# A change to a kernel

A Trainium2 kernel in raw Bass. Each change is traced through the code before it is run; then its result is given, and at the end why.

## The inputs

From the reference program:

~~~python
D_MODEL = 4096
BATCH = 1
SEQ = 256
DEPTH = 1
CHUNK = 64
Q_BLOCK = 128
HEAD_DIM = 128
ATTN_WIDTH = D_MODEL // 2
ATTN_HEADS = ATTN_WIDTH // HEAD_DIM
RNN_WIDTH = D_MODEL // 2
RNN_BLOCKS = 16
RNN_BLOCK_DIM = RNN_WIDTH // RNN_BLOCKS
CONV_W = 4
RG_C = 8.0
N_BRANCH = 2
EPS = 1e-6
IN_SPLITS = (ATTN_WIDTH, ATTN_WIDTH, ATTN_WIDTH, ATTN_WIDTH, ATTN_HEADS, RNN_WIDTH, RNN_WIDTH)
IN_COLS = sum(IN_SPLITS)
kernel_name = "hybrid_fox_rglru_gated_merge"
_drawn_inputs = setup_inputs
def setup_inputs(seed: int = 0) -> dict:
    key = jax.random.key(seed)
    ks = jax.random.split(key, 24)
    D = D_MODEL
    f32 = jnp.float32
    nrm = lambda k, shape, s: jax.random.normal(k, shape, f32) * s
    x = nrm(ks[0], (BATCH, SEQ, D), 1.0)
    c = nrm(ks[1], (BATCH, D), 1.0)
    w_ada = nrm(ks[2], (D, 3 * D), 0.5 * D ** -0.5)
    b_ada = nrm(ks[3], (3 * D,), 0.02)
    norm_w = 1.0 + nrm(ks[4], (D,), 0.02)
    w_in = nrm(ks[5], (D, IN_COLS), D ** -0.5)
    b_f = 3.0 + nrm(ks[6], (ATTN_HEADS,), 0.5)
    q_norm_w = 1.0 + nrm(ks[7], (HEAD_DIM,), 0.02)
    k_norm_w = 1.0 + nrm(ks[8], (HEAD_DIM,), 0.02)
    conv_w = nrm(ks[9], (CONV_W, RNN_WIDTH), CONV_W ** -0.5)
    conv_b = nrm(ks[10], (RNN_WIDTH,), 0.02)
    w_rg_a = nrm(ks[11], (RNN_BLOCKS, RNN_BLOCK_DIM, RNN_BLOCK_DIM), RNN_BLOCK_DIM ** -0.5)
    b_rg_a = nrm(ks[12], (RNN_WIDTH,), 0.02)
    w_rg_x = nrm(ks[13], (RNN_BLOCKS, RNN_BLOCK_DIM, RNN_BLOCK_DIM), RNN_BLOCK_DIM ** -0.5)
    b_rg_x = nrm(ks[14], (RNN_WIDTH,), 0.02)
    a_base = jax.random.uniform(ks[15], (RNN_WIDTH,), f32, 0.9, 0.999)
    sig_l = a_base ** (1.0 / RG_C)
    lru_lambda = jnp.log(sig_l) - jnp.log1p(-sig_l)
    w_br_attn = nrm(ks[16], (ATTN_WIDTH, D), ATTN_WIDTH ** -0.5)
    w_br_rnn = nrm(ks[17], (RNN_WIDTH, D), RNN_WIDTH ** -0.5)
    w_gate = nrm(ks[18], (D, N_BRANCH * D), D ** -0.5)
    b_gate = nrm(ks[19], (N_BRANCH * D,), 0.02)
    w_out = nrm(ks[20], (D, D), D ** -0.5)
    return {"x": x, "c": c, "w_ada": w_ada, "b_ada": b_ada, "norm_w": norm_w,
            "w_in": w_in, "b_f": b_f, "q_norm_w": q_norm_w, "k_norm_w": k_norm_w,
            "conv_w": conv_w, "conv_b": conv_b, "w_rg_a": w_rg_a, "b_rg_a": b_rg_a,
            "w_rg_x": w_rg_x, "b_rg_x": b_rg_x, "lru_lambda": lru_lambda,
            "w_br_attn": w_br_attn, "w_br_rnn": w_br_rnn, "w_gate": w_gate,
            "b_gate": b_gate, "w_out": w_out}
def setup_inputs(seed=0):
    import zlib
    import numpy as np
    out = dict(_drawn_inputs(seed))
    spreads = {}
    factors = {'b_ada': 3.884,
     'norm_w': 8.0,
     'b_f': 6.715,
     'q_norm_w': 8.0,
     'k_norm_w': 8.0,
     'conv_b': 6.569,
     'w_rg_a': 2.871,
     'b_rg_a': 64.0,
     'b_rg_x': 41.322,
     'b_gate': 21.846}
    for name, (base, spread) in spreads.items():
        noise = np.random.default_rng([zlib.crc32(name.encode()), seed]).standard_normal(out[name].shape)
        drawn = base * np.exp(spread * noise) if base else spread * noise
        out[name] = __import__('jax').numpy.asarray(drawn.astype(out[name].dtype))
    for name, factor in factors.items():
        out[name] = (out[name] * factor).astype(out[name].dtype)
    return out
~~~

## The kernel

This version passes the check below. Parts that the changes do not touch are left out, as marked.

~~~python
from contextlib import ExitStack
import concourse.bass as bass
from concourse import mybir
F32 = mybir.dt.float32
F32R = mybir.dt.float32r
ALU = mybir.AluOpType
ACT = mybir.ActivationFunctionType
AX = mybir.AxisListType
P = 128
D = 4096
SEQ = 256
NT = SEQ // P
KT = D // P
HEADS = 16
# ... lines 15 to 18 left out
CW = 512
UK = 2
BPJ = CW // P
LAND = 4
PARTS = 2
ACCS = 2
CH = D // CW
GU = D // (UK * P)
RU = WIDTH // (UK * P)
XR_COL = 4 * WIDTH + HEADS
K_BLK, V_BLK, ZA_BLK, XR_BLK, ZR_BLK = 16, 32, 48, 64, 80
# ... lines 30 to 40 left out
BY_PE, JOINED = 3, 12
WARM = 28
RING = 3
EARLY_SLOT = 0, 1, 2, 8, 9, 10, 11, 12, 13, 14
EARLY = len(EARLY_SLOT)
# ... lines 46 to 52 left out
    (tiles, units), (later_tiles, later_units) = ADA_PACE
# ... lines 54 to 64 left out
RING_COUNT = []
for i in range(TILES):
    before = RING_COUNT[i - RING] if i >= EARLY + RING else 0
# ... lines 68 to 100 left out
KINDS = [("za", ZA_BLK, 3 * WIDTH), ("q", 0, 0), ("k", K_BLK, WIDTH), ("v", V_BLK, 2 * WIDTH),
         ("zr", ZR_BLK, XR_COL + WIDTH), ("xr", XR_BLK, XR_COL)]
COLUMNS = {}
for place, job in enumerate(ENDING):
    kind, blk0, col0 = KINDS[place // 4]
    COLUMNS[job] = (kind, place % 4, blk0 + place % 4 * BPJ, col0 + place % 4 * CW)
JOBS = []
UNITS = []
def add_job(kind, index, units, k0):
    JOBS.append((kind, index, len(UNITS), units, k0))
    for i in range(units):
        UNITS.append((len(JOBS) - 1, k0 + i))
# ... lines 113 to 115 left out
for cc in range(CH):
    add_job("ga", cc, GU, 0)
    add_job("ba", cc, RU, 0)
N_R = len(UNITS)
for cc in range(CH):
# ... lines 121 to 130 stand in the diff
THIRD_END = group_last(GROUPS - 1)
ACC_OF, PRIOR = [], []
for j, (kind, index, u0, units, _) in enumerate(JOBS):
    free = [a for a in range(ACCS + 1) if a < ACCS or kind == "w" and u0 + units <= THIRD_END]
# ... lines 135 to 140 stand in the diff
    if kind != "w" or index[1] or index[2] or u0 + units > THIRD_END:
        return False
    return ACC_OF[j] < ACCS
SEEDED = [j for j in range(len(JOBS)) if seeded(j)]
FREED = []
by_act = by_dve = 0
for kind, index, *_ in JOBS:
# ... lines 148 to 153 stand in the diff
FINAL = {}
for j, (kind, index, *_) in enumerate(JOBS):
    if kind == "w" and index[2]:
        FINAL[COLUMNS[index[0]][:2]] = j
def is_silu(j):
    kind, index, *_ = JOBS[j]
# ... lines 160 to 166 stand in the diff
N_F = group_at(GROUPS - 1, READY) + 1
STATS_AT, n_stats, stat_u = {}, 0, 0
for what, blk0 in (("q", 0), ("k", K_BLK)):
# ... lines 170 to 195 left out
MT_AT = {N_O - RU + 1 + 2 * k: k for k in range(CH)}
# ... lines 197 to 202 left out
        self.eng, self.sem, self.n = eng, sem, 0
        self.last = None
    def did(self, instruction, sem=None, value=None):
        if sem is None:
            self.n += 1
            instruction.then_inc(self.sem, 1)
            self.last = (self.sem, self.n)
        else:
            instruction.then_inc(sem, 1)
            self.last = (sem, value)
    def sync(self):
        if self.last is not None:
            self.eng.wait_ge(*self.last)
def build(nc, x, c, w_ada, b_ada, norm_w, w_in, b_f, q_norm_w, k_norm_w, conv_w, conv_b,
# ... lines 217 to 219 left out
    with ctx:
# ... lines 221 to 226 left out
        def at(name, shape, dt, offset):
            return nc.alloc_sbuf_tensor_at(name, shape, dt, offset=offset)
        def psum(name, shape):
            return ctx.enter_context(nc.psum_tensor(name, shape, F32))
        def sem(name):
            return ctx.enter_context(nc.semaphore(name))
        K = 1024
# ... lines 234 to 236 left out
        r_scr = region(12 * K)
        h_hi = at("h_hi", [P, KT, NT, P], F32R, r_hi)
        h_lo = at("h_lo", [P, KT, NT, P], F32R, r_lo)
# ... lines 240 to 247 left out
        blk = lambda b: r_store + b * K
        x_full = at("x_full", [P, NT, D], F32, blk(0))
        ada_first = at("ada_first", [P, FIRST_TILES, 2, 2, CHANNELS], F32, blk(32))
        ya_hi = at("ya_hi", [P, HEADS, NT, P], F32R, blk(0))
        ya_lo = at("ya_lo", [P, HEADS, NT, P], F32R, blk(K_BLK))
        yr_hi = at("yr_hi", [P, BLOCKS, NT, P], F32R, blk(XR_BLK))
        yr_lo = at("yr_lo", [P, BLOCKS, NT, P], F32R, blk(ZR_BLK))
# ... lines 255 to 261 stand in the diff
        raw1 = at("raw1", [P, P], F32, r_wlo)
        raw2 = at("raw2", [P, P], F32, r_wlo + 512)
        ident = at("ident", [P, P], F32, region(512))
# ... lines 265 to 308 left out
        wrg_hi = at("wrg_hi", [P, 2, P], F32R, r_scr + 7 * K)
        wrg_lo = at("wrg_lo", [P, 2, P], F32R, r_scr + 8 * K)
        bx = at("bx", [P, SEQ], F32, r_scr + 10 * K)
        hh = at("hh", [P, SEQ], F32, r_scr + 11 * K)
# ... lines 313 to 319 stand in the diff
        ps_d = psum("ps_d", [P, 512])
        bank4 = ps_t[:, 0].rearrange("p a b c -> p (a b c)")
        bank5 = ps_t[:, 1].rearrange("p a b c -> p (a b c)")
        tq = bank4.rearrange("p (a b) -> p a b", a=4)
# ... lines 324 to 329 left out
        accs = [ps_acc[:, 0], ps_acc[:, 1], ps_t[:].rearrange("p a b c d -> p a (b c d)")]
        turned_bank = lambda i: ps_acc[:, i // NT % ACCS, i % NT].rearrange("p (k t d) -> p k t d", k=2, t=NT)
        first_columns = lambda s, kk: (ps_c, ps_d)[kk][:, s * P:(s + 1) * P]
        landed = [sem(f"landed{i}") for i in range(LAND)]
# ... lines 334 to 336 left out
        hi_rdy, hi_used = sem("hi_rdy"), sem("hi_used")
        split_done, unit_done = sem("split_done"), sem("unit_done")
        acc_free, acc_copied = sem("acc_free"), sem("acc_copied")
# ... lines 340 to 373 left out
                                                sem("ones_rdy"))
        rsum, rg_rdy, rbias_in = sem("rsum"), sem("rg_rdy"), sem("rbias_in")
# ... lines 376 to 382 stand in the diff
        w_in_v, w_gate_v, w_out_v = rows(w_in), rows(w_gate), rows(w_out)
        w_ba_v, w_br_v = rows(w_br_attn), rows(w_br_rnn)
        ada_v = w_ada.rearrange("(p t) (s n) -> p t s n", t=ADA_T, s=3)
        x_v = x.rearrange("b (t p) n -> p (b t) n", p=P)
        y_v = y.rearrange("b (t p) n -> p (b t) n", p=P)
        def weights(n):
# ... lines 389 to 396 stand in the diff
        block = ctx.enter_context(nc.Block())
        @block.gpsimd
# ... lines 399 to 422 left out
        def _(sp_):
# ... lines 424 to 431 left out
            def load_ada(i):
                g = tile_group(i)
                rows, c0, c1 = 2 // SIZES[g], FROM_UNIT[g] * CHANNELS, FROM_UNIT[g + 1] * CHANNELS
                if i < EARLY:
                    slot = EARLY_SLOT[i]
                    sp_.wait_ge(ada_used, first_rows(2 * slot + 2))
                    dst, landed_sem = ada_first[:, slot].rearrange("p t s n -> p (t s n)"), ada_first_in[slot]
                else:
                    b = i - EARLY
                    if b >= RING:
                        sp_.wait_ge(ada_used, ADA_DONE[i - RING])
                    if i == TILE_AT[GROUPS - 1]:
                        sp_.wait_ge(colsum, GROUPS)
                    dst, landed_sem = ada_ring[:, b % RING].rearrange("p a n -> p (a n)"), ada_in[b % RING]
# ... lines 446 to 451 stand in the diff
                load_first(a)
            ada_at = {}
            for i in range(TILES):
                ada_at.setdefault(ada_pace(i), []).append(i)
            b_gate_v = b_gate.rearrange("(a n) -> a n", a=1)
            b_ada_v = b_ada.rearrange("(a n) -> a n", a=1)
            for n in range(N_ALL):
# ... lines 459 to 461 left out
                if n == N_F:
                    sp_.wait_ge(ada_used, group_done(GROUPS - 1))
                    sp_.dma_start(wf[:], w_in_v[:, :, 4 * WIDTH:XR_COL]).then_inc(wf_in, 16)
                if n == N_F + 22:
                    sp_.wait_ge(f_sum, 1)
# ... lines 467 to 481 left out
                if N_A <= n < N_O:
                    g, u = divmod(n - N_A, GU + RU)
                    if u == (GU if g == 0 else 6):
# ... lines 485 to 488 left out
                        else:
                            sp_.wait_ge(gate_used, g - CH)
# ... lines 491 to 493 left out
                if n == N_R + 4:
                    sp_.wait_ge(unit_done, N_R)
                if n in RES_AT:
                    q, t = RES_AT[n]
                    i = q * RES_TILES + t
                    if i >= RES_SLOTS:
                        sp_.wait_ge(res_used, i - RES_SLOTS + 1)
                    sp_.dma_start(res_land[:, i % RES_SLOTS], ada_v[:, t, 2, q * 2 * CW:(q + 1) * 2 * CW]
                                  ).then_inc(res_in[i % RES_SLOTS], 16)
                if N_R <= n < N_O and (n - N_R) % (2 * (GU + RU)) == 8:
                    q = (n - N_R) // (2 * (GU + RU))
# ... lines 505 to 535 stand in the diff
                act.activation(w_hi[:, n % PARTS], land[:, n % LAND], ACT.Copy).then_inc(hi_rdy, 1)
            def scale_x(i):
                for t in range(NT):
                    part = x_full[:, t, i * 1024:(i + 1) * 1024]
                    act.activation(part, part, ACT.Copy, scale=rstd[:, t:t + 1]).then_inc(xs_rdy, 1)
            def take_xt(i):
                act.wait_ge(xt_t, i + 1)
                act.activation(xt[:, 2 * i:2 * i + 2], turned_bank(i), ACT.Copy).then_inc(xt_rdy, 1)
            def round_sums(g):
                act.wait_ge(ada_used, group_done(g))
                act.activation(acc_hi[g][:], acc[g][:], ACT.Copy).then_inc(sums_hi, 1)
# ... lines 547 to 622 left out
            def rg_step(off, n):
# ... lines 624 to 650 left out
                if off == RG_EVERY + 7:
                    act.wait_ge(hh_rdy, n + 1)
                    act.activation(yr_hi[:, n].rearrange("p t d -> p (t d)"), hh[:], ACT.Copy).then_inc(yr_h, 1)
            def mt_round(k):
                act.wait_ge(mt_t, k + 1)
                act.activation(h_hi[:, k * BPJ:(k + 1) * BPJ], mt_ps, ACT.Copy).then_inc(mt_h, 1)
            def seed(j):
                index = JOBS[j][1]
                prior = FREED[[i for i in range(j) if JOBS[i][0] == "w" and JOBS[i][1][0] == index[0]][-1]]
                act.wait_ge(freed_sem[prior[0]], prior[1])
                emptied = FREED[PRIOR[j]]
                act.wait_ge(freed_sem[emptied[0]], emptied[1])
# ... lines 663 to 671 stand in the diff
                j = UNITS[n - PARTS][0]
                if n - PARTS == last_unit(j) and FREED[j][0] == "act":
                    act.wait_ge(unit_done, n - PARTS + 1)
# ... lines 675 to 722 left out
                if N_A <= n < N_O + 3:
                    g, u = divmod(n - N_A, GU + RU)
                    if u == GU + 2:
                        act.wait_ge(acc_free, FREED[N_W_JOBS + 2 * g][1])
                        act.activation(gate[:], gate[:], ACT.Sigmoid).then_inc(gate_rdy, 1)
                if n + 2 in RSUM_AT:
                    q = RSUM_AT.index(n + 2)
                    act.wait_ge(res_used, (q + 1) * RES_TILES)
                    if q:
                        act.wait_ge(rsum, q)
# ... lines 733 to 738 stand in the diff
            def lo(n):
                dve.wait_ge(hi_rdy, n + 1)
                if n >= PARTS:
# ... lines 742 to 753 stand in the diff
                else:
                    dve.wait_ge(ada_used, done)
                    ins = dve.scalar_tensor_tensor(sums, src, cvec[:, t:t + 1], sums, ALU.mult, ALU.add)
                ins.then_inc(ada_used, 1)
            def ada_first_tile(a):
                dve.wait_ge(ada_first_in[a], 32 if a < FIRST_TILES - 1 else 16)
                flat = [sums[:].rearrange("p s n -> p (s n)") for sums in acc_first]
                for r in range(2):
                    t = 2 * a + r
                    sums, done = (flat[r], first_rows(t) - 1) if a <= JOINED else (flat[0], first_rows(t))
# ... lines 764 to 902 left out
            def empty(j):
# ... lines 904 to 906 left out
                if kind == "w":
# ... lines 908 to 911 left out
                    before = FREED[jobs[-1]]
                    dve.wait_ge(freed_sem[before[0]], before[1])
                    if is_silu(j):
                        dve.tensor_tensor(view, view, part, ALU.add).then_inc(z_sum, 1)
                    else:
                        dve.tensor_tensor(part, view, part, ALU.add).then_inc(acc_free, 1)
                if kind in ("ga", "gr"):
                    g = index + (CH if kind == "gr" else 0)
                    dve.wait_ge(bias_in, g * 32 + 32)
                    dve.tensor_tensor(gate[:], sums, gate[:], ALU.add).then_inc(acc_free, 1)
                if kind == "ba":
                    dve.wait_ge(gate_rdy, index + 1)
                    dve.tensor_tensor(merged[:, index], sums, gate[:], ALU.mult).then_inc(acc_free, 1)
                if kind == "br":
                    dve.wait_ge(gate_rdy, CH + index + 1)
# ... lines 927 to 942 stand in the diff
                dve.tensor_tensor(part, accs[ACC_OF[j]].rearrange("p t (b d) -> p b t d", d=P), part,
                                  ALU.mult).then_inc(acc_free, 1)
# ... lines 945 to 1009 left out
            def rg_step(off, n):
# ... lines 1011 to 1046 left out
                if off == RG_EVERY + 8:
                    dve.wait_ge(yr_h, n + 1)
                    dve.tensor_tensor(yr_lo[:, n].rearrange("p t d -> p (t d)"), hh[:],
                                      yr_hi[:, n].rearrange("p t d -> p (t d)").bitcast(F32),
                                      ALU.subtract).then_inc(yr_rdy, 1)
            def res_sum(q, t):
# ... lines 1053 to 1055 left out
                if t == 0:
# ... lines 1057 to 1060 left out
                    ins = dve.tensor_scalar(racc[:], src, cvec[:, 0:1], None, ALU.mult)
                else:
                    dve.wait_ge(res_used, i)
                    ins = dve.scalar_tensor_tensor(racc[:], src, cvec[:, t:t + 1], racc[:], ALU.mult, ALU.add)
                ins.then_inc(res_used, 1)
            def mt_lo(k):
                dve.wait_ge(mt_h, k + 1)
                dve.tensor_tensor(h_lo[:, k * BPJ:(k + 1) * BPJ], mt_ps,
                                  h_hi[:, k * BPJ:(k + 1) * BPJ].bitcast(F32), ALU.subtract).then_inc(mt_rdy, 1)
            ada_at = {}
            for i in range(TILES):
                ada_at.setdefault(ada_use(i), []).append(i)
            n_silu = 0
            for n in range(N_ALL):
                soon = [j for j in EMPTY_AT.get(n, []) if j + 1 < len(JOBS) and JOBS[j + 1][3] <= 2 and n > THIRD_END]
                for j in soon:
# ... lines 1077 to 1084 stand in the diff
                        if len(ada_at[n]) > 1:
                            ada(i, 1)
                for j in EMPTY_AT.get(n, []):
# ... lines 1088 to 1132 left out
                if n - 2 in RSUM_AT:
                    q = RSUM_AT.index(n - 2)
                    dve.wait_ge(rsum, q + 1)
                    dve.wait_ge(rbias_in, q * 16 + 16)
                    for i, bank in enumerate((ps_c, ps_d)):
                        dve.tensor_tensor(res_gate[:, 2 * q + i], bank[:], res_gate[:, 2 * q + i], ALU.add
# ... lines 1139 to 1150 stand in the diff
                j, k = UNITS[n]
                parts = {"ba": (ya_hi, ya_lo), "br": (yr_hi, yr_lo)}.get(JOBS[j][0], (h_hi, h_lo))
                return [lambda kk, t, part=part: part[:, k * UK + kk, t] for part in parts]
            def unit(n):
                j, k = UNITS[n]
                l_hi, l_lo = left(n)
# ... lines 1157 to 1164 stand in the diff
                pe.wait_ge(hi_rdy, n + 1)
                if n == N_ALL - 1:
                    last_unit_by_rows(sums, l_hi, l_lo, n)
                    return
                if n == 0:
# ... lines 1170 to 1177 left out
                    low = [(kk, t) for kk in range(UK) for t in range(NT)]
                    for kk, t in low[:-1]:
                        pe.matmul(sums[:, t], l_hi(kk, t), w_lo[:, 0, kk], start=False, stop=False)
                    for kk in range(UK):
                        pe.wait_ge(h_rdy, kk + 1)
                        for t in range(NT):
                            ins = pe.matmul(sums[:, t], l_lo(kk, t), w_hi[:, 0, kk], start=False,
                                            stop=last and (kk, t) == (UK - 1, 0))
                    ins.then_inc(hi_used, 1)
                    kk, t = low[-1]
                    pe.matmul(sums[:, t], l_hi(kk, t), w_lo[:, 0, kk], start=False, stop=last).then_inc(unit_done, 1)
                    return
                for kk in range(UK):
                    for t in range(NT):
                        pe.matmul(sums[:, t], l_hi(kk, t), w_hi[:, n % PARTS, kk],
                                  start=first and kk == 0 and not added, stop=False, skip_group_check=added)
                        ins = pe.matmul(sums[:, t], l_lo(kk, t), w_hi[:, n % PARTS, kk], start=False,
# ... lines 1195 to 1200 stand in the diff
                    for t in range(NT):
                        ins = pe.matmul(sums[:, t], l_hi(kk, t), w_lo[:, n % PARTS, kk],
                                        start=False, stop=last and kk == UK - 1, skip_group_check=added)
                ins.then_inc(unit_done, 1)
            def last_unit_by_rows(sums, l_hi, l_lo, n):
                for t in range(NT):
# ... lines 1207 to 1211 left out
                    for kk in range(UK):
                        ins = pe.matmul(sums[:, t], l_hi(kk, t), w_lo[:, n % PARTS, kk],
# ... lines 1214 to 1298 left out
            def rg_step(off, n):
                if off == 0:
# ... lines 1301 to 1304 left out
                    for s in range(2):
                        for t in range(NT):
                            ins = pe.transpose(rt[n % 2][:, s * 2 + t], store[:, (XR_BLK, ZR_BLK)[s] + n, t], ident[:])
                    ins.then_inc(xz_t, 1)
                if off == RG_EVERY:
# ... lines 1310 to 1313 left out
                    for s in range(2):
                        pe.matmul(ps_g[:, s], wrg_hi[:, s], xc_hi[:], start=True, stop=False)
                        pe.matmul(ps_g[:, s], wrg_hi[:, s], xc_lo[:], start=False, stop=False)
                        ins = pe.matmul(ps_g[:, s], wrg_lo[:, s], xc_hi[:], start=False, stop=True)
                    ins.then_inc(rg_done, 1)
# ... lines 1319 to 1324 stand in the diff
                        ins = pe.transpose(mt_ps[:, kk, t], merged[:, k, t, kk * P:(kk + 1) * P], ident[:])
                ins.then_inc(mt_t, 1)
            def turn_x(i):
# ... lines 1328 to 1330 left out
                for kk in range(2):
                    for t in range(NT):
                        k = 2 * i + kk
                        ins = pe.transpose(turned_bank(i)[:, kk, t], x_full[:, t, k * P:(k + 1) * P], ident[:])
                ins.then_inc(xt_t, 1)
            pe.wait_ge(consts, 5)
            pe.wait_ge(small_in, 144)
            pe.transpose(bank4[:, 0:98], raw1[0:98, :], ident[0:98, 0:98]).then_inc(cols_t, 1)
# ... lines 1339 to 1353 left out
            for n in range(N_ALL):
                j, k = UNITS[n]
                if n < N_A and GROUP_OF[k] > groups_seen:
                    groups_seen = GROUP_OF[k]
                    pe.wait_ge(h_rdy, UK + groups_seen)
                if n == N_A + GU:
                    pe.wait_ge(ya_rdy, HEADS)
                if n == N_R + GU:
# ... lines 1362 to 1367 stand in the diff
                        sum_ada(g)
                if n == N_F + 4:
                    f_product()
                if n == N_F + 19:
                    pe.wait_ge(f_sum, 1)
                    for t in range(NT):
                        ins = pe.transpose(bank4[:, t * HEADS:(t + 1) * HEADS], ff[:, t * P:(t + 1) * P],
                                           ident[0:HEADS, 0:HEADS])
                    ins.then_inc(f_turned, 1)
# ... lines 1377 to 1395 left out
def kernel(**inputs):
# ... lines 1397 to 1401 left out
    for name in _INS:
        a = np.ascontiguousarray(inputs[name])
        arrays[f"in_{name}"] = a
        args.append(nc.dram_tensor(f"in_{name}", a.shape, mybir.dt.from_np(a.dtype), kind="ExternalInput").ap())
# ... lines 1406 to 1409 left out
~~~

## The check

Each version is built for the chip and then run in the instruction-level simulator with its race detector on. The run must end, and the outputs must be finite and agree with the reference within bounds. A version can fail by a data race, a semaphore race, a deadlock, NaN or inf, wrong values, a read of memory that it has not written, or a refusal by the build. The simulator fills memory that was never written with NaN and refuses most reads of bytes that still belong to an earlier tile.

## Change 1, to the kernel above

~~~diff
--- before.py
+++ after.py
@@ -121,10 +121,31 @@
     add_job("gr", cc, GU, 0)
     add_job("br", cc, RU, 0)
 N_O = len(UNITS)
-for cc in range(CH):
-    add_job("out", cc, GU, 0)
+add_job("out", 0, GU, 0)
+JOINT = (CH - 2) // 2
+PATTERN = "SOOOOSOSOSOSOSOO"
+SEVEN = [2 * i for i in range(PATTERN.count("S"))]
+EIGHT = [p for p in range(GU) if p not in SEVEN]
+JOINT_AT, SEVEN_AT = [], []
+for q in range(JOINT):
+    JOINT_AT.append(len(UNITS))
+    JOBS.append(("pair", q, len(UNITS), 2 * len(EIGHT), 0))
+    plain = iter(EIGHT)
+    for what in PATTERN:
+        if what == "S":
+            SEVEN_AT.append(len(UNITS))
+        else:
+            p = next(plain)
+            UNITS += [(len(JOBS) - 1, p), (len(JOBS) - 1, p)]
+N_END = len(UNITS)
+add_job("out", CH - 1, GU, 0)
 N_ALL = len(UNITS)
-N_GATED = N_ALL - GU
+SEVENS = len(SEVEN)
+COMB_AT = {N_O + 6 + 2 * i if i < 4 else N_O + GU + 2 + 4 * (i - 4): i for i in range(SEVENS)}
+def side(n):
+    return (n - JOBS[UNITS[n][0]][2]) % 2
+def slot_of(cc):
+    return (cc + 1) % 2
 N_W_JOBS = len(PLAN)
 def last_unit(j):
     return JOBS[j][2] + JOBS[j][3] - 1
@@ -135,6 +156,10 @@
     users = {a: max((i for i in range(j) if ACC_OF[i] == a), default=-1) for a in free}
     ACC_OF.append(min(free, key=lambda a: (users[a], a)))
     PRIOR.append(users[ACC_OF[j]])
+FIRST_OUT = next(j for j in range(len(JOBS)) if JOBS[j][0] == "out")
+LEFT_ACC, RIGHT_ACC = 1 - ACC_OF[FIRST_OUT], ACC_OF[FIRST_OUT]
+for j in range(FIRST_OUT + 1, len(JOBS)):
+    ACC_OF[j] = LEFT_ACC
 LAST_THIRD = max(j for j in range(len(JOBS)) if ACC_OF[j] == ACCS)
 def seeded(j):
     kind, index, u0, units, _ = JOBS[j]
@@ -148,6 +173,8 @@
     if kind == "w" and index[1] or len(FREED) in SEEDED:
         by_act += 1
         FREED.append(("act", by_act))
+    elif kind in ("out", "pair"):
+        FREED.append(("out", 0))
     else:
         by_dve += 1
         FREED.append(("dve", by_dve))
@@ -160,7 +187,7 @@
     return kind == "w" and index[2] and COLUMNS[index[0]][0] in ("za", "zr")
 EMPTY_AT, SILU_AT = {}, {}
 for j in range(len(JOBS)):
-    if FREED[j][0] == "dve":
+    if FREED[j][0] == "dve" or JOBS[j][:2] == ("out", 0):
         EMPTY_AT.setdefault(last_unit(j) + 2, []).append(j)
     if is_silu(j):
         SILU_AT[last_unit(j) + 4] = j
@@ -255,7 +282,19 @@
         merged = at("merged", [P, CH, NT, CW], F32, blk(V_BLK))
         res_gate = at("res_gate", [P, CH, CW], F32, blk(0))
         res_land = at("res_land", [P, RES_SLOTS, 2 * CW], F32, blk(K_BLK))
-        x_out = at("x_out", [P, 2, NT, CW], F32, blk(XR_BLK))
+        x_out = at("x_out", [P, 2, NT, CW], F32, blk(88))
+        comb_hi = at("comb_hi", [P, SEVENS, UK, NT, P], F32R, blk(16))
+        comb_lo = at("comb_lo", [P, SEVENS, UK, NT, P], F32R, blk(16) + SEVENS * 2 * K)
+        comb = [at(f"comb{i}", [P, UK, NT, P], F32, blk(32 + 4 * i)) for i in range(SEVENS)]
+        tsum = at("tsum", [P, 4, CW], F32, blk(40))
+        whole = at("whole", [P, 4, CW], F32, blk(48))
+        four = at("four", [P, 2, 4, CW], F32, blk(56))
+        raw_hi = at("raw_hi", [P, 3, CW], F32R, blk(72))
+        raw_lo = at("raw_lo", [P, 3, CW], F32R, blk(78))
+        odd_hi = at("odd_hi", [P, 2, CW], F32R, blk(84))
+        odd_lo = at("odd_lo", [P, 2, CW], F32R, r_scr)
+        even_hi = at("even_hi", [P, 2, CW], F32R, r_scr + 4 * K)
+        even_lo = at("even_lo", [P, 2, CW], F32R, r_scr + 8 * K)
         land = at("land", [P, LAND, UK, CW], F32, r_land)
         w_hi = at("w_hi", [P, PARTS, UK, CW], F32R, r_whi)
         w_lo = at("w_lo", [P, PARTS, UK, CW], F32R, r_wlo)
@@ -313,7 +352,6 @@
         racc = at("racc", [P, 2 * CW], F32, r_scr + 4 * K)
         racc_lo = at("racc_lo", [P, 2 * CW], F32R, r_scr + 4 * K)
         racc_hi = at("racc_hi", [P, 2 * CW], F32R, r_scr + 8 * K)
-        otmp = at("otmp", [P, NT, CW], F32, r_scr)
         ps_acc = psum("ps_acc", [P, ACCS, NT, CW])
         ps_t = psum("ps_t", [P, 2, NT, NT, P])
         ps_c = psum("ps_c", [P, 512])
@@ -376,7 +414,11 @@
         merged_rdy, mt_t, mt_h, mt_rdy = sem("merged_rdy"), sem("mt_t"), sem("mt_h"), sem("mt_rdy")
         xo_in = [sem(f"xo_in{i}") for i in range(2)]
         ot_rdy, out_rdy = sem("ot_rdy"), sem("out_rdy")
-        gated = sem("gated")
+        four_in = [sem(f"four_in{i}") for i in range(2)]
+        comb_in, comb_rdy, comb_h, comb_l = sem("comb_in"), sem("comb_rdy"), sem("comb_h"), sem("comb_l")
+        tsum_rdy, seven_hi, seven_lo, seven_done = (sem("tsum_rdy"), sem("seven_hi"), sem("seven_lo"),
+                                                    sem("seven_done"))
+        first_kept, mixed_free, plain_free = sem("first_kept"), sem("mixed_free"), sem("plain_free")
         stored = [sem(f"stored{i}") for i in range(2)]
         freed_sem = {"act": acc_copied, "dve": acc_free}
         rows = lambda w: w.rearrange("(k p) n -> p k n", p=P)
@@ -389,8 +431,11 @@
             j, k = UNITS[n]
             kind, index = JOBS[j][:2]
             src, col = {"w": (w_in_v, 0), "ga": (w_gate_v, 0), "gr": (w_gate_v, D), "ba": (w_ba_v, 0),
-                        "br": (w_br_v, 0), "out": (w_out_v, 0)}[kind]
-            col += COLUMNS[index[0]][3] if kind == "w" else index * CW
+                        "br": (w_br_v, 0), "out": (w_out_v, 0), "pair": (w_out_v, 0)}[kind]
+            if kind == "pair":
+                col = (1 + 2 * index + side(n)) * CW
+            else:
+                col += COLUMNS[index[0]][3] if kind == "w" else index * CW
             return src[:, k * UK:(k + 1) * UK, col:col + CW]
         mt_ps = ps_t[:].rearrange("p a b c d -> p (a b) c d")
         f_dram = nc.dram_tensor("f_dram", (HEADS, SEQ), F32).ap()
@@ -446,6 +491,22 @@
                 dst = dst.rearrange("p (t s n) -> p t s n", t=rows, s=2)
                 for r in range(rows):
                     sp_.dma_start(dst[:, r], ada_v[:, (i - TILE_AT[g]) * rows + r, 0:2, c0:c1]).then_inc(landed_sem, 16)
+            def load_x(cc, before):
+                if before:
+                    sp_.wait_ge(stored[slot_of(cc)], before * 16)
+                sp_.dma_start(x_out[:, slot_of(cc)], x_v[:, :, cc * CW:(cc + 1) * CW]).then_inc(xo_in[slot_of(cc)], 16)
+            def store_y(cc):
+                sp_.dma_start(y_v[:, :, cc * CW:(cc + 1) * CW], x_out[:, slot_of(cc)]).then_inc(stored[slot_of(cc)], 16)
+            def load_four(s):
+                if s >= 2:
+                    sp_.wait_ge(seven_lo, (s - 2) * 3 + 1)
+                elif s == 0:
+                    sp_.wait_ge(mt_rdy, CH)
+                q, p = s // SEVENS, SEVEN[s % SEVENS]
+                for i, kk in enumerate((1, 0)):
+                    sp_.dma_start(four[:, s % 2, 2 * i:2 * i + 2].rearrange("p a n -> p (a n)"),
+                                  w_out_v[:, p * UK + kk, (1 + 2 * q) * CW:(3 + 2 * q) * CW]
+                                  ).then_inc(four_in[s % 2], 16)
             for t in range(NT):
                 sp_.dma_start(x_full[:, t, :], x_v[:, t, :]).then_inc(x_in[t], 16)
             for a in range(FIRST_TILES):
@@ -505,31 +566,35 @@
                     sp_.dma_start(res_gate[:, 2 * q:2 * q + 2].rearrange("p a n -> p (a n)"),
                                   b_ada_v[:, 2 * D + q * 2 * CW:2 * D + (q + 1) * 2 * CW]
                                   .to_broadcast([P, 2 * CW])).then_inc(rbias_in, 16)
-                if n >= N_O:
-                    cc, u = divmod(n - N_O, GU)
-                    if cc == 0 and u == 6:
-                        sp_.wait_ge(unit_done, N_O)
-                    if u == 8:
-                        if cc >= 2:
-                            sp_.wait_ge(stored[cc % 2], cc // 2 * 16)
-                        sp_.dma_start(x_out[:, cc % 2], x_v[:, :, cc * CW:(cc + 1) * CW]
-                                      ).then_inc(xo_in[cc % 2], 16)
-                    if u == 10 and cc >= 1:
-                        sp_.wait_ge(out_rdy, cc)
-                        sp_.dma_start(y_v[:, :, (cc - 1) * CW:cc * CW], x_out[:, (cc - 1) % 2]
-                                      ).then_inc(stored[(cc - 1) % 2], 16)
+                if n == N_O + 6:
+                    sp_.wait_ge(unit_done, N_O)
+                if n == N_O + 8:
+                    load_x(0, 0)
+                if n + 3 in SEVEN_AT:
+                    load_four(SEVEN_AT.index(n + 3))
+                for q in range(JOINT):
+                    if n == JOINT_AT[q] + 8:
+                        sp_.wait_ge(out_rdy, q + 1)
+                        for cc in ((2 * q - 1, 2 * q) if q else (0,)):
+                            store_y(cc)
+                    if n == JOINT_AT[q] + 12:
+                        load_x(2 * q + 1, q)
+                        load_x(2 * q + 2, q + 1)
+                if n == N_END + 8:
+                    sp_.wait_ge(out_rdy, JOINT + 1)
+                    store_y(CH - 3)
+                    store_y(CH - 2)
+                if n == N_END + 12:
+                    load_x(CH - 1, JOINT)
             for t in range(NT):
-                sp_.wait_ge(out_rdy, CH + t)
-                sp_.dma_start(y_v[:, t, (CH - 1) * CW:], x_out[:, 1, t]).then_inc(stored[1], 16)
-            sp_.wait_ge(stored[0], 16 * CH // 2)
-            sp_.wait_ge(stored[1], 16 * CH // 2 + 16)
+                sp_.wait_ge(out_rdy, JOINT + 2 + t)
+                sp_.dma_start(y_v[:, t, (CH - 1) * CW:], x_out[:, slot_of(CH - 1), t]).then_inc(stored[slot_of(CH - 1)], 16)
+            sp_.wait_ge(stored[slot_of(CH - 2)], 16 * CH // 2)
+            sp_.wait_ge(stored[slot_of(CH - 1)], 16 * CH // 2 + 16)
         @block.scalar
         def _(act):
             def hi(n):
-                if n >= N_GATED:
-                    act.wait_ge(gated, n - N_GATED + 1)
-                else:
-                    act.wait_ge(landed[n % LAND], n // LAND * 16 + 16)
+                act.wait_ge(landed[n % LAND], n // LAND * 16 + 16)
                 if n >= PARTS:
                     act.wait_ge(hi_used, n - PARTS + 1)
                     act.wait_ge(split_done, n - PARTS + 1)
@@ -663,9 +728,37 @@
                 b0 = COLUMNS[index[0]][2]
                 act.activation(accs[ACC_OF[j]].rearrange("p t (b d) -> p t b d", d=P),
                                store[:, b0:b0 + BPJ].rearrange("p b t d -> p t b d"), ACT.Copy).then_inc(seeded, 1)
+            def keep_tiles(i):
+                act.wait_ge(mt_t, i + 1)
+                act.activation(comb[i][:], mt_ps[:, 0:UK], ACT.Copy).then_inc(comb_in, 1)
+            def comb_round(i):
+                act.wait_ge(comb_rdy, i + 1)
+                act.activation(comb_hi[:, i], comb[i][:], ACT.Copy).then_inc(comb_h, 1)
+            def seven_round(s):
+                act.wait_ge(four_in[s % 2], s // 2 * 32 + 32)
+                if s:
+                    act.wait_ge(seven_done, s)
+                act.activation(raw_hi[:], four[:, s % 2, 0:3], ACT.Copy).then_inc(seven_hi, 1)
+                act.wait_ge(tsum_rdy, 2 * s + 1)
+                act.activation(odd_hi[:], tsum[:, 0:2], ACT.Copy).then_inc(seven_hi, 1)
+                act.wait_ge(tsum_rdy, 2 * s + 2)
+                act.activation(even_hi[:], tsum[:, 2:4], ACT.Copy).then_inc(seven_hi, 1)
+            def keep_first(q):
+                act.wait_ge(seven_done, (q + 1) * SEVENS)
+                if q:
+                    act.wait_ge(out_rdy, q + 1)
+                else:
+                    act.wait_ge(comb_l, SEVENS)
+                act.activation(whole[:, 0], ps_c[:], ACT.Copy).then_inc(first_kept, 1)
             n_stat = n_silu = 0
             for n in range(PARTS, N_ALL):
                 hi(n)
+                if n - 1 in COMB_AT:
+                    comb_round(COMB_AT[n - 1])
+                if n + 1 in SEVEN_AT:
+                    seven_round(SEVEN_AT.index(n + 1))
+                if n - 1 in SEVEN_AT and SEVEN_AT.index(n - 1) % SEVENS == SEVENS - 1:
+                    keep_first(SEVEN_AT.index(n - 1) // SEVENS)
                 j = UNITS[n][0]
                 if j in SEEDED and n == JOBS[j][2]:
                     seed(j)
@@ -733,6 +826,8 @@
                     act.activation(racc_hi[:], racc[:], ACT.Copy).then_inc(racc_h, 1)
                 if n - 2 in MT_AT:
                     mt_round(MT_AT[n - 2])
+                    if MT_AT[n - 2] < SEVENS:
+                        keep_tiles(MT_AT[n - 2])
         @block.vector
         def _(dve):
             st = Steps(dve, dve_step)
@@ -742,12 +837,6 @@
                     dve.wait_ge(unit_done, n - PARTS + 1)
                 dve.tensor_tensor(w_lo[:, n % PARTS], land[:, n % LAND], w_hi[:, n % PARTS].bitcast(F32),
                                   ALU.subtract).then_inc(split_done, 1)
-            def gate_weights(n):
-                dve.wait_ge(landed[n % LAND], n // LAND * 16 + 16)
-                if n == N_GATED:
-                    dve.wait_ge(rg_rdy, CH)
-                dve.tensor_tensor(land[:, n % LAND], land[:, n % LAND], res_gate[:, CH - 1].unsqueeze(1)
-                                  .to_broadcast([P, UK, CW]), ALU.mult).then_inc(gated, 1)
             def ada_row(sums, src, t, done, first=False):
                 if t == 0 or first:
                     ins = dve.tensor_scalar(sums, src, cvec[:, t:t + 1], None, ALU.mult)
@@ -927,16 +1016,72 @@
                     dve.tensor_tensor(gate[:], sums, gate[:], ALU.mult).then_inc(acc_free, 1)
                     dve.wait_ge(acc_free, FREED[j][1])
                     dve.tensor_tensor(merged[:, index], merged[:, index], gate[:], ALU.add).then_inc(gate_used, 1)
-                if kind == "out" and index < CH - 1:
-                    dve.wait_ge(xo_in[index % 2], index // 2 * 16 + 16)
-                    if index:
-                        dve.wait_ge(out_rdy, index)
+                if kind == "out" and index == 0:
+                    dve.wait_ge(xo_in[slot_of(0)], 16)
                     dve.wait_ge(rg_rdy, CH)
-                    dve.tensor_tensor(otmp[:], sums, res_gate[:, index].unsqueeze(1)
-                                      .to_broadcast([P, NT, CW]), ALU.mult).then_inc(acc_free, 1)
-                    dve.wait_ge(acc_free, FREED[j][1])
-                    dve.tensor_tensor(x_out[:, index % 2], x_out[:, index % 2], otmp[:], ALU.add
-                                      ).then_inc(out_rdy, 1)
+                    st.did(dve.tensor_tensor(sums, sums, res_gate[:, 0].unsqueeze(1).to_broadcast([P, NT, CW]), ALU.mult))
+                    st.sync()
+                    dve.tensor_tensor(x_out[:, slot_of(0)], sums, x_out[:, slot_of(0)], ALU.add).then_inc(out_rdy, 1)
+            def comb_sums(i):
+                dve.wait_ge(comb_in, i + 1)
+                (a11, a21), (a12, a22) = [[comb[i][:, kk, t] for t in range(NT)] for kk in range(UK)]
+                st.did(dve.tensor_tensor(a22, a21, a22, ALU.subtract))
+                st.did(dve.tensor_tensor(a21, a21, a11, ALU.subtract))
+                st.sync()
+                st.did(dve.tensor_tensor(a11, a11, a22, ALU.subtract))
+                st.sync()
+                dve.tensor_tensor(a12, a12, a11, ALU.subtract).then_inc(comb_rdy, 1)
+            def comb_low(i):
+                dve.wait_ge(comb_h, i + 1)
+                dve.tensor_tensor(comb_lo[:, i], comb[i][:], comb_hi[:, i].bitcast(F32), ALU.subtract).then_inc(comb_l, 1)
+            def four_sums(s):
+                b21, b22, b12 = [four[:, s % 2, i] for i in (0, 1, 3)]
+                dve.wait_ge(four_in[s % 2], s // 2 * 32 + 32)
+                if s:
+                    dve.wait_ge(seven_hi, 3 * s)
+                dve.tensor_tensor(tsum[:, 0:2], four[:, s % 2, 1:3], b12.unsqueeze(1).to_broadcast([P, 2, CW]), ALU.add
+                                  ).then_inc(tsum_rdy, 1)
+                dve.wait_ge(tsum_rdy, 2 * s + 1)
+                st.did(dve.tensor_tensor(tsum[:, 2], tsum[:, 1], b22, ALU.add))
+                st.sync()
+                dve.tensor_tensor(tsum[:, 3], tsum[:, 2], b21, ALU.add).then_inc(tsum_rdy, 1)
+            def seven_low(s):
+                if s:
+                    dve.wait_ge(seven_done, s)
+                dve.wait_ge(seven_hi, 3 * s + 1)
+                dve.tensor_tensor(raw_lo[:], four[:, s % 2, 0:3], raw_hi[:].bitcast(F32), ALU.subtract).then_inc(seven_lo, 1)
+                dve.wait_ge(seven_hi, 3 * s + 2)
+                dve.tensor_tensor(odd_lo[:], tsum[:, 0:2], odd_hi[:].bitcast(F32), ALU.subtract).then_inc(seven_lo, 1)
+                dve.wait_ge(seven_hi, 3 * s + 3)
+                dve.tensor_tensor(even_lo[:], tsum[:, 2:4], even_hi[:].bitcast(F32), ALU.subtract).then_inc(seven_lo, 1)
+            def join_mixed(q):
+                dve.wait_ge(seven_done, (q + 1) * SEVENS)
+                dve.wait_ge(first_kept, q + 1)
+                st.did(dve.tensor_tensor(whole[:, 3], ps_d[:], whole[:, 0], ALU.subtract))
+                st.sync()
+                st.did(dve.tensor_tensor(whole[:, 1:3], ps_t[:].rearrange("p a b c d -> p a (b c d)"),
+                                         whole[:, 3:4].to_broadcast([P, 2, CW]), ALU.add))
+                st.sync()
+                dve.tensor_tensor(whole[:, 3], bank5, whole[:, 1], ALU.add).then_inc(mixed_free, 1)
+            def join_left(q):
+                dve.wait_ge(unit_done, JOINT_AT[q] + 2 * len(EIGHT) - 1)
+                st.did(dve.tensor_tensor(whole[:, 0], accs[LEFT_ACC][:, 0], whole[:, 0], ALU.add))
+                dve.tensor_tensor(whole[:, 1], accs[LEFT_ACC][:, 1], whole[:, 1], ALU.subtract).then_inc(plain_free, 1)
+            def join_right(q):
+                dve.wait_ge(unit_done, JOINT_AT[q] + 2 * len(EIGHT))
+                dve.wait_ge(mixed_free, q + 1)
+                st.did(dve.tensor_tensor(whole[:, 2], accs[RIGHT_ACC][:, 0], whole[:, 2], ALU.add))
+                dve.tensor_tensor(whole[:, 3], accs[RIGHT_ACC][:, 1], whole[:, 3], ALU.add).then_inc(plain_free, 1)
+            def gate_whole(q):
+                sums = whole[:].rearrange("p (c t) n -> p c t n", c=2)
+                st.sync()
+                dve.wait_ge(plain_free, 2 * q + 2)
+                st.did(dve.tensor_tensor(sums, sums, res_gate[:, 2 * q + 1:2 * q + 3].unsqueeze(2)
+                                         .to_broadcast([P, 2, NT, CW]), ALU.mult))
+                st.sync()
+                for cc in (2 * q + 1, 2 * q + 2):
+                    dve.wait_ge(xo_in[slot_of(cc)], (cc // 2 + 1) * 16)
+                dve.tensor_tensor(x_out[:], sums, x_out[:], ALU.add).then_inc(out_rdy, 1)
             def silu_mul(j):
                 b0 = COLUMNS[JOBS[j][1][0]][2]
                 part = store[:, b0:b0 + BPJ]
@@ -1077,8 +1222,22 @@
                     empty(j)
                 if n >= PARTS:
                     lo(n)
-                if n + 2 >= N_GATED and n + 2 < N_ALL:
-                    gate_weights(n + 2)
+                if n in COMB_AT:
+                    comb_sums(COMB_AT[n])
+                if n - 2 in COMB_AT:
+                    comb_low(COMB_AT[n - 2])
+                if n + 2 in SEVEN_AT:
+                    four_sums(SEVEN_AT.index(n + 2))
+                if n + 1 in SEVEN_AT:
+                    seven_low(SEVEN_AT.index(n + 1))
+                if n - 1 in SEVEN_AT and SEVEN_AT.index(n - 1) % SEVENS == SEVENS - 1:
+                    join_mixed(SEVEN_AT.index(n - 1) // SEVENS)
+                for q in range(JOINT):
+                    if n == JOINT_AT[q] + 2 * len(EIGHT):
+                        join_left(q)
+                        join_right(q)
+                    if n == JOINT_AT[q] + 2 * len(EIGHT) + 1:
+                        gate_whole(q)
                 for i in ada_at.get(n, []):
                     if SIZES[tile_group(i)] == 1:
                         ada(i, 0)
@@ -1139,12 +1298,15 @@
                                           ).then_inc(rg_rdy, 1)
                 if n - 2 in MT_AT:
                     mt_lo(MT_AT[n - 2])
-            j, cc = len(JOBS) - 1, CH - 1
-            dve.wait_ge(xo_in[1], CH // 2 * 16)
-            dve.wait_ge(out_rdy, cc)
+            cc = CH - 1
+            dve.wait_ge(xo_in[slot_of(cc)], CH // 2 * 16)
+            dve.wait_ge(out_rdy, JOINT + 1)
             for t in range(NT):
                 dve.wait_ge(unit_done, N_ALL - 1 + t + 1)
-                dve.tensor_tensor(x_out[:, 1, t], accs[ACC_OF[j]][:, t], x_out[:, 1, t], ALU.add).then_inc(out_rdy, 1)
+                st.did(dve.tensor_tensor(whole[:, t], accs[ACC_OF[-1]][:, t], res_gate[:, cc], ALU.mult))
+                st.sync()
+                dve.tensor_tensor(x_out[:, slot_of(cc), t], whole[:, t], x_out[:, slot_of(cc), t], ALU.add
+                                  ).then_inc(out_rdy, 1)
         @block.tensor
         def _(pe):
             def left(n):
@@ -1157,8 +1319,13 @@
                 first, last = n == JOBS[j][2], n == last_unit(j)
                 sums = accs[ACC_OF[j]]
                 added = j in SEEDED
+                if JOBS[j][0] == "pair":
+                    pair_unit(n)
+                    return
                 if first and added:
                     pe.wait_ge(seeded, SEEDED.index(j) + 1)
+                elif n == N_END:
+                    pe.wait_ge(plain_free, 2 * JOINT - 1)
                 elif first and PRIOR[j] >= 0:
                     who, count = FREED[PRIOR[j]]
                     pe.wait_ge(freed_sem[who], count)
@@ -1195,6 +1362,57 @@
                                         stop=False, skip_group_check=added)
                 ins.then_inc(hi_used, 1)
                 low_weights(n, sums, l_hi, last, added)
+            def pair_unit(n):
+                j, p = UNITS[n]
+                l_hi, l_lo = left(n)
+                right, last = side(n), n >= last_unit(j) - 1
+                sums = accs[RIGHT_ACC if right else LEFT_ACC]
+                opens = n == JOBS[j][2] + 1
+                pe.wait_ge(hi_rdy, n + 1)
+                for kk in range(UK):
+                    for t in range(NT):
+                        pe.matmul(sums[:, t], l_hi(kk, t), w_hi[:, n % PARTS, kk],
+                                  start=opens and (kk, t) == (0, 1), stop=False, skip_group_check=True)
+                        ins = pe.matmul(sums[:, t], l_lo(kk, t), w_hi[:, n % PARTS, kk], start=False,
+                                        stop=False, skip_group_check=True)
+                ins.then_inc(hi_used, 1)
+                low_weights(n, sums, l_hi, last, True)
+            def seven_products(s):
+                q, i = divmod(s, SEVENS)
+                p, first, last = SEVEN[i], i == 0, i == SEVENS - 1
+                if first and q:
+                    pe.wait_ge(mixed_free, q)
+                if first and not q:
+                    pe.wait_ge(mt_rdy, CH)
+                    pe.wait_ge(comb_in, SEVENS)
+                    pe.wait_ge(rg_rdy, CH)
+                if not q:
+                    pe.wait_ge(comb_l, i + 1)
+                tile = lambda kk, t: (h_hi[:, p * UK + kk, t], h_lo[:, p * UK + kk, t])
+                mix = lambda kk, t: (comb_hi[:, i, kk, t], comb_lo[:, i, kk, t])
+                pe.wait_ge(seven_lo, 3 * s + 1)
+                product(ps_c[:], tile(0, 0), raw_hi[:, 2], raw_lo[:, 2], first, last)
+                pe.wait_ge(seven_lo, 3 * s + 2)
+                product(bank4, mix(0, 1), odd_hi[:, 0], odd_lo[:, 0], first, last)
+                product(bank5, mix(1, 1), odd_hi[:, 1], odd_lo[:, 1], first, last)
+                pe.wait_ge(seven_lo, 3 * s + 3)
+                product(ps_d[:], mix(0, 0), even_hi[:, 0], even_lo[:, 0], first, last)
+                if first and q:
+                    pe.wait_ge(plain_free, 2 * q - 1)
+                elif first:
+                    pe.wait_ge(acc_free, FREED[FIRST_OUT - 1][1])
+                product(accs[LEFT_ACC][:, 0], tile(1, 0), raw_hi[:, 0], raw_lo[:, 0], first, False)
+                if first and q:
+                    pe.wait_ge(plain_free, 2 * q)
+                elif first:
+                    pe.wait_ge(out_rdy, 1)
+                product(accs[RIGHT_ACC][:, 0], mix(1, 0), raw_hi[:, 1], raw_lo[:, 1], first, False)
+                product(accs[LEFT_ACC][:, 1], tile(1, 1), even_hi[:, 1], even_lo[:, 1], first, False
+                        ).then_inc(seven_done, 1)
+            def product(bank, tiles, high, low, first, last):
+                pe.matmul(bank, tiles[0], high, start=first, stop=False, skip_group_check=True)
+                pe.matmul(bank, tiles[1], high, start=False, stop=False, skip_group_check=True)
+                return pe.matmul(bank, tiles[0], low, start=False, stop=last, skip_group_check=True)
             def low_weights(n, sums, l_hi, last, added):
                 pe.wait_ge(split_done, n + 1)
                 for kk in range(UK):
@@ -1319,6 +1537,7 @@
             def mt_turn(k):
                 if k:
                     pe.wait_ge(mt_rdy, k)
+                    pe.wait_ge(comb_in, min(k, SEVENS))
                 pe.wait_ge(gate_used, k + 1)
                 for kk in range(BPJ):
                     for t in range(NT):
@@ -1362,6 +1581,8 @@
                     pe.wait_ge(yr_rdy, BLOCKS)
                 if N_O <= n < N_O + GU and k % 2 == 0:
                     pe.wait_ge(mt_rdy, k // 2 + 1)
+                if n in SEVEN_AT:
+                    seven_products(SEVEN_AT.index(n))
                 unit(n)
                 for g in range(1, GROUPS):
                     if n == group_last(g) + 1:
~~~

### Trace

**1. Hunks in order.**
- Jobs: `out 0`, three "pair" jobs, then `out 7`; tables SEVEN, EIGHT, JOINT_AT, SEVEN_AT, COMB_AT, slot_of.
- LEFT_ACC/RIGHT_ACC override ACC_OF; FREED gains ("out",0); EMPTY_AT keeps only `out 0`.
- SBUF: x_out moves to blk 88; comb, comb_hi/lo, tsum, whole, four, raw, odd, even added; otmp dropped.
- Semaphores four_in, comb_*, tsum_rdy, seven_*, first_kept, mixed_free, plain_free; `gated` gone.
- `weights`: pair columns. SP: load_x, store_y, load_four, new tail.
- ACT: keep_tiles, comb_round, seven_round, keep_first; gated `hi` removed.
- DVE: sums, lows, joins, gating, new tail; gate_weights removed.
- PE: pair_unit, seven_products, product, extra mt_turn wait.

**2. Counts.** GU=16, JOINT=3. PATTERN has S at 0,5,7,9,11,13: six S, ten O. SEVEN=[0,2,4,6,8,10], EIGHT has ten. A pair has 20 units. Relative to N_O: JOINT_AT=16,36,56; N_END=76; first sevens at 16,24,26,28,30,32. The iterator `plain` is consumed exactly.

**3. Is the algebra right?** `four` holds b21,b22,b11,b12. tsum = b22+b12, b11+b12, b11+b12+b22, then that plus b21. comb: a22'=a21-a22, a21'=a21-a11, a11'=a11-a21+a22, a12'=a12-a11'. With X=ps_d-a11b11, bank4+X = -a21b11+a22(b11+b12+b22). `whole[:, 1]` = LEFT[1] minus that = a21b11+a22b21, correct. bank5+X plus a12'b22 = a11b12+a12b22, correct. bank4+bank5+X = a21b12+a22b22, correct. LEFT[0]+a11b11 is correct. Plain products add into the same signs.

**4. Do the copied tiles match?** SEVEN[i]=2i uses K tiles 4i and 4i+1; mt_turn(i) holds tiles 4i..4i+3, and `mt_ps[:, 0:UK]` is the first two. They match.

**5. SBUF overlaps (K).** merged 32-64, comb[i] at 32+4i (2 each), comb_hi 16-28, comb_lo 28-40, tsum 40-48, whole 48-56, four 56-72, raw 72-84, odd_hi 84-88, x_out 88-96. comb[i] covers merged[i] after `act.wait_ge(mt_t, i + 1)`. comb_lo[2] (32-34) covers comb[0]: comb_low(0) ran at 8, comb_low(2) at 12, and the comb_h wait covers ACT's read. comb_lo[4] covers comb[1], last read at 10, written at 20. tsum covers comb[2] and comb[3]: at DVE 14, comb_low(3) precedes four_sums(0). whole covers comb[4] and comb[5]: keep_first(0) waits `comb_l, SEVENS`. four covers merged's tail and yr: SP waited unit_done N_O at +6 and mt_rdy 8. even_hi covers racc; the last RSUM lines are left out, so its place is not guessed, but DVE's out-0 wait on its own rg_rdy needs RSUM finished before iteration 17.

**6. PSUM starts.** Each [:, t] is one 2 KiB bank. LEFT[0], LEFT[1], RIGHT[0], ps_c, ps_d, bank4 and bank5 open with `start=first` in products. RIGHT[1] opens in the second unit of a pair at (kk,t)=(0,1). Every bank gets exactly one start, before its first accumulating write, as the Trainium skill's zero-region rule for PSUM requires.

**7. Can seven 0 block?** PE at 16 waits out_rdy 1, given by DVE's empty at iteration 17. lo(17) needs hi 17, which needs hi_used 16 and split_done 16: both come from units before the seven. No cycle. mt_rdy 8 comes at DVE 9; the sources of seven_lo 1..3 are DVE 15, ACT 15, four_sums at 14 and SP 13.

**8. Later sevens.** s=2: load at SP 23 waits seven_lo 1 (DVE 15); four_sums at 24 waits seven_hi 6 (ACT 23); seven_low at 25 waits seven_done 2, which PE gives at 24 from seven_low(1) at 23. s=5 at 32: keep_first(0) at ACT 33, join_mixed at DVE 33, both after seven_done 6. s=6 at 36: mixed_free 1, then plain_free 1 and 2 from DVE 36, whose unit_done 35 and 36 need only earlier units. Last: N_END waits plain_free 5, from join_left(2) at DVE 76. No cycle.

**9. Is join_left's first read released too early?** PE waits plain_free, incremented by the second DVE instruction. The Trainium skill calls VectorE strict FIFO, and the increment fires on completion. The earlier read precedes it; the four_sums reads released by seven_lo rest on the same order. Data dependencies inside DVE all have `st.sync()` or a semaphore wait.

**10. x_out.** slot_of: cc0→1, 1→0, 2→1, 7→0. Waits for cc=2: 32; cc=7: 64, the fourth load on slot 0. load_x(1,0), load_x(2,1): stored[1]≥16 after cc0's store at +8. out_rdy runs 1, then 2,3,4, then 5,6; SP's final waits are 5 and 6. Final totals are 64 and 80. four_in gains 32 per load, waited at s//2*32+32, with no second load of a slot in flight.

**11. Operand legality.** Each join takes one PSUM tensor plus SBUF; out 0 multiplies PSUM in place in fp32 with res_gate. Hi and lo operands are rounded by writes to F32R tensors. freed_sem["out"] is never looked up: pair returns early and N_END has its own branch.

**12. keep_tiles against mt_lo.** mt_round increments mt_h, then ACT reads `mt_ps[:, 0:UK]` (bank4) in keep_tiles; DVE's mt_lo, released by that mt_h, reads both banks. Nothing orders the two reads. Both are reads, so no bytes change under either, and PE's next overwrite waits for mt_rdy and `comb_in`. The Trainium skill on PSUM warns that ScalarE and VectorE reads of one bank and quadrant at once raise a collision on the chip. Whether the simulator's detector counts two reads is not shown. This stays a hazard, possible rather than certain.

**13. Weighing.** Arithmetic, counts, overlaps and progress close on printed lines. The riskiest new access is keep_tiles' read beside mt_lo; its data are protected by `pe.wait_ge(comb_in, min(k, SEVENS))`, but its bank is shared in time. A detector concerned with conflicting data would accept it. The forecast is a pass, with a bank conflict as the leading alternative.

Verdict before the run: it passes the check (chance of passing: 66 in 100).

### Result

The version failed with a data race.

~~~text
PsumBankConflict: PSUM bank conflict (core 0): DVE READ(ps_t) and the earlier Activation READ(ps_t) both use PSUM bank 4, partitions 0-31, and nothing orders them: the earlier instruction is Activation instruction #1389 and engine DVE is only synchronized with Activation instructions through #1388.
Prior Instruction I-7505 : ACT Activation wait:S[mt_t]>=1 out=[dt.float32@comb0_88_set:[[512, 128], [1, 512]]] in=[dt.float32@ps_t_set:[[1024, 128], [1, 512]], 0, 1, 0] func=ActivationFunctionType.Copy  update:S[comb_in]++1
Current Instruction I-13141 : DVE TensorTensor wait:S[mt_h]>=1 out=[dt.float32r@h_lo_50_set:[[8192, 128], [1, 1024]]] in=[dt.float32@ps_t_set:[[1024, 128], [1, 1024]], dt.float32@h_hi_49_set:[[8192, 128], [1, 1024]]] op=AluOpType.subtract  update:S[mt_rdy]++1
~~~

## Why change 1 failed

Another version passed the same check. Against the failing version:

~~~diff
--- before.py
+++ after.py
@@ -1039,6 +1039,9 @@
                 dve.wait_ge(four_in[s % 2], s // 2 * 32 + 32)
                 if s:
                     dve.wait_ge(seven_hi, 3 * s)
+                    dve.wait_ge(seven_lo, 3 * s)
+                else:
+                    dve.wait_ge(comb_l, 4)
                 dve.tensor_tensor(tsum[:, 0:2], four[:, s % 2, 1:3], b12.unsqueeze(1).to_broadcast([P, 2, CW]), ALU.add
                                   ).then_inc(tsum_rdy, 1)
                 dve.wait_ge(tsum_rdy, 2 * s + 1)
@@ -1210,6 +1213,8 @@
                 ins.then_inc(res_used, 1)
             def mt_lo(k):
                 dve.wait_ge(mt_h, k + 1)
+                if k < SEVENS:
+                    dve.wait_ge(comb_in, k + 1)
                 dve.tensor_tensor(h_lo[:, k * BPJ:(k + 1) * BPJ], mt_ps,
                                   h_hi[:, k * BPJ:(k + 1) * BPJ].bitcast(F32), ALU.subtract).then_inc(mt_rdy, 1)
             ada_at = {}
~~~

`mt_round` rounds `mt_ps` and increments `mt_h`. Then `keep_tiles` reads the bank again: `act.activation(comb[i][:], mt_ps[:, 0:UK], ACT.Copy)`. DVE's `mt_lo` waits only for `mt_h` and reads all of `mt_ps`.

At k = 0, I-13141 is released by `S[mt_h]>=1`, which covers Activation instructions through #1388. Instruction #1389 is I-7505, the `comb0` copy; it increments `comb_in`, on which `mt_lo` does not wait. `ps_acc` takes four banks, so `ps_t` takes banks 4 and 5. I-7505 reads 512 fp32 values, one 2 KiB bank; I-13141 reads 1024. They meet in bank 4 unordered.

Before the change `mt_round` was the ACT read that `mt_h` announced, so that wait ordered the two engines here.

Of the repair's three waits, the one that bears on this message is `dve.wait_ge(comb_in, k + 1)` for `k < SEVENS`, the six trips with a `keep_tiles`; the two in `four_sums` put DVE's writes to `tsum` behind its own earlier reads of those bytes. The wait is for the copy's completion, so it cures the conflict. It adds no cycle: `keep_tiles` waits only on `mt_t`.

The rule is in the message and in the Trainium skill's page on PSUM: two engines may not access one bank and quadrant together, reads included. By that page's measurements a chip would be harmed where the reads overlap: error 1004 and mostly wrong read data. This kernel was not run on a chip.

The trace in hindsight. Step 12 failed at its close. It named the exact pair and the lack of an order, and even cited the collision rule, then called the fault "possible rather than certain" because "Whether the simulator's detector counts two reads is not shown". The check fails a version for a data race, and the cited rule covers two reads. Step 13 then assumed that "A detector concerned with conflicting data would accept it". The missing order is fixed in the code: `mt_h` fires before `keep_tiles`, and `mt_lo` waits on nothing later. `pe.wait_ge(comb_in, min(k, SEVENS))` protects the bank from PE's overwrite only and says nothing of DVE.

Step 9 rests its answer on `join_left` on strict FIFO on VectorE and on the increment firing on completion. The message reports nothing there, and the passing version keeps `join_left` unchanged. The step's last sentence, that dependencies inside DVE "all have `st.sync()` or a semaphore wait", is false of overwrites: `four_sums` rewrites `tsum` after `seven_low` has read it, and its wait on `seven_hi` covers only ACT's reads. Step 5 likewise rests on program order alone where `tsum` covers `comb[2]` and `comb[3]`. The passing version adds waits on `seven_lo` and `comb_l` at these two places; the runs do not show whether the check would have failed without them.

To carry over. When a change adds a second read of a PSUM bank on one engine after the increment that releases another engine's read, check that the other engine also waits for the new read. Two reads of one bank and quadrant by ScalarE and VectorE are a conflict even though no data change.
